# A change to a kernel

A Trainium2 kernel in Tile. Each change is traced through the code before it is run; then its result is given, and at the end why.

## The inputs

From the reference program:

~~~python
D_MODEL = 2048
BATCH = 1
SEQ = 512
DEPTH = 2
CONV_CH = 1024
CONV_GROUPS = 8
CONV_K = 31
MLA_HEADS = 8
QK_NOPE = 128
QK_ROPE = 64
V_HEAD = 128
Q_RANK = 512
KV_RANK = 512
ROPE_BASE = 10000.0
Q_BLOCK = 128
MLA_WIDTH = MLA_HEADS * V_HEAD
HGRN_HEADS = 16
HGRN_EXPAND = 128
HGRN_FDIM = HGRN_HEADS * HGRN_EXPAND
HGRN_HEAD_V = D_MODEL // HGRN_HEADS
HGRN_CHUNK = 64
EPS = 1e-6
N_EVEN = (DEPTH + 1) // 2
N_ODD = DEPTH // 2
EVEN_MIX = CONV_CH + MLA_WIDTH
EVEN_IN = 3 * CONV_CH + Q_RANK + KV_RANK + QK_ROPE + MLA_WIDTH
ODD_IN = 2 * HGRN_FDIM + 2 * D_MODEL
kernel_name = "hybrid_conv_mla_hgrn2_gated"
_drawn_inputs = setup_inputs
def setup_inputs(seed: int = 0) -> dict:
    key = jax.random.key(seed)
    ks = jax.random.split(key, 18)
    def nrm(k, shape, scale):
        return jax.random.normal(k, shape, jnp.float32) * scale
    def gain(k, shape):
        return 1.0 + 0.02 * jax.random.normal(k, shape, jnp.float32)
    return {
        "x": nrm(ks[0], (BATCH, SEQ, D_MODEL), 1.0),
        "ev_norm_g": gain(ks[1], (N_EVEN, D_MODEL)),
        "ev_w_in": nrm(ks[2], (N_EVEN, D_MODEL, EVEN_IN), D_MODEL ** -0.5),
        "conv_w": nrm(ks[3], (N_EVEN, CONV_K, CONV_CH), CONV_K ** -0.5),
        "conv_b": nrm(ks[4], (N_EVEN, CONV_CH), 0.02),
        "conv_ln_g": gain(ks[5], (N_EVEN, CONV_CH)),
        "conv_ln_b": nrm(ks[6], (N_EVEN, CONV_CH), 0.02),
        "mla_q_norm_g": gain(ks[7], (N_EVEN, Q_RANK)),
        "mla_w_uq": nrm(ks[8], (N_EVEN, Q_RANK, MLA_HEADS, QK_NOPE + QK_ROPE), Q_RANK ** -0.5),
        "mla_kv_norm_g": gain(ks[9], (N_EVEN, KV_RANK)),
        "mla_w_ukv": nrm(ks[10], (N_EVEN, KV_RANK, MLA_HEADS, QK_NOPE + V_HEAD), KV_RANK ** -0.5),
        "ev_w_out": nrm(ks[11], (N_EVEN, EVEN_MIX, D_MODEL), EVEN_MIX ** -0.5),
        "od_norm_g": gain(ks[12], (N_ODD, D_MODEL)),
        "od_w_in": nrm(ks[13], (N_ODD, D_MODEL, ODD_IN), D_MODEL ** -0.5),
        "hgrn_lb_logits": nrm(ks[14], (DEPTH, HGRN_FDIM), 0.5),
        "hgrn_norm_g": gain(ks[15], (N_ODD, HGRN_HEAD_V)),
        "od_w_out": nrm(ks[16], (N_ODD, D_MODEL, D_MODEL), D_MODEL ** -0.5),
        "final_norm_g": gain(ks[17], (D_MODEL,)),
    }
def setup_inputs(seed=0):
    import zlib
    import numpy as np
    out = dict(_drawn_inputs(seed))
    spreads = {}
    factors = {'ev_norm_g': 4.98,
     'conv_b': 12.136,
     'conv_ln_g': 27.148,
     'conv_ln_b': 27.199,
     'mla_q_norm_g': 8.0,
     'mla_kv_norm_g': 8.0,
     'od_norm_g': 8.511,
     'hgrn_norm_g': 37.979,
     'final_norm_g': 7.983}
    for name, (base, spread) in spreads.items():
        noise = np.random.default_rng([zlib.crc32(name.encode()), seed]).standard_normal(out[name].shape)
        drawn = base * np.exp(spread * noise) if base else spread * noise
        out[name] = __import__('jax').numpy.asarray(drawn.astype(out[name].dtype))
    for name, factor in factors.items():
        out[name] = (out[name] * factor).astype(out[name].dtype)
    return out
~~~

## The kernel

This version passes the check below.

~~~python
from contextlib import ExitStack
import concourse.bass as bass
import concourse.tile as tile
from concourse import mybir
from concourse._compat import with_exitstack
F32 = mybir.dt.float32
F32R = mybir.dt.float32r
BF16 = mybir.dt.bfloat16
U8 = mybir.dt.uint8
AF = mybir.ActivationFunctionType
ALU = mybir.AluOpType
AX = mybir.AxisListType
P = 128
S = 512
D = 2048
NK = 16
EPS = 1e-6
CONV_K = 31
QSCALE = 192 ** -0.5
NEG = -1e30
WARM = 11
AHEAD = 0
MAN = "PE"
N_WTILES = 288
LAST = 2 * N_WTILES - NK
V_EVG, V_ODG, V_FING = 0, 16, 32
V_CW = 48
V_CB = V_CW + 8 * CONV_K
V_LNG = V_CB + 8
V_LNB = V_LNG + 8
V_QG = V_LNB + 8
V_KVG = V_QG + 4
V_L0 = V_KVG + 4
V_L1 = V_L0 + 16
V_HG = V_L1 + 16
NV = V_HG + 1
STORES = [0, 4, 8, 12, 14, 16]
@with_exitstack
def trunk(ctx: ExitStack, tc: tile.TileContext, x, w, vec, cst, rope, msk, out, order):
    nc = tc.nc
    dve, act, pool, pe = nc.vector, nc.scalar, nc.gpsimd, nc.tensor
    ctx.enter_context(tc.manual_schedule(engines={getattr(mybir.EngineType, e) for e in MAN.split()}))
    cp = ctx.enter_context(tc.tile_pool(name="cp", bufs=1))
    hp = ctx.enter_context(tc.tile_pool(name="hp", bufs=1))
    rawp = ctx.enter_context(tc.tile_pool(name="rawp", bufs=3))
    wsp = ctx.enter_context(tc.tile_pool(name="wsp", bufs=4))
    sm = ctx.enter_context(tc.tile_pool(name="sm", bufs=4))
    tp = ctx.enter_context(tc.tile_pool(name="tp", bufs=2))
    ectx = ctx.enter_context(ExitStack())
    tpc = [ectx.enter_context(tc.tile_pool(name="tpc", bufs=2)), "c"]
    psm = ctx.enter_context(tc.tile_pool(name="psm", bufs=5, space=bass.MemoryType.PSUM))
    psx = ctx.enter_context(tc.tile_pool(name="psx", bufs=3, space=bass.MemoryType.PSUM))
    def ps_mm():
        return psm.tile([P, S], F32, name="mm", tag="mm")
    def ps_x():
        return psx.tile([P, S], F32, name="aux", tag="aux")
    def tmp(name="t", bufs=None):
        if name == "c":
            return tpc[0].tile([P, S], F32, name=name, tag=tpc[1])
        return tp.tile([P, S], F32, name=name, tag=name, bufs=bufs)
    chains = []
    def spawn(gen):
        chains.append(gen)
        return gen
    def tick():
        for g in list(chains):
            if next(g, chains) is chains:
                chains.remove(g)
    def finish(*gens):
        while any(g in chains for g in gens):
            for g in [g for g in chains if g in gens]:
                if next(g, chains) is chains:
                    chains.remove(g)
    nhalf = cp.tile([P, 4], F32, name="nhalf")
    pool.memset(nhalf, -0.5)
    warm = cp.tile([P, 4], F32, name="warm")
    act.activation(warm, nhalf, AF.Tanh)
    wz = cp.tile([P, S], BF16, name="wz", tag="rb")
    dve.memset(wz, 0.0)
    wps = ps_x()
    for _ in range(WARM):
        pe.matmul(wps, wz[:, 0:P], wz, start=True, stop=True)
    vs = cp.tile([P, NV], F32, name="vs")
    nc.scalar.dma_start(vs, vec)
    raws = []
    count = [0, 0]
    def prefetch(parts=1):
        raw = rawp.tile([P, 2 * S], F32, name="raw", tag="raw")
        n = 2 * S // parts
        for i in range(parts):
            nc.sync.dma_start(raw[:, i * n:(i + 1) * n], w[count[1]][:, i * n:(i + 1) * n])
            if i + 1 < parts:
                yield
        count[1] += 1
        raws.append(raw)
    ready = []
    def prepare():
        n = len(ready)
        if n % 2 == 0 and count[1] == n // 2:
            for _ in prefetch():
                pass
        src = raws[n // 2][:, (n % 2) * S:(n % 2 + 1) * S]
        if n >= LAST:
            t = htile(n - LAST)
        else:
            t = (wsp.tile([P, S], F32R, name="wh", tag="wh"), wsp.tile([P, S], F32R, name="wl", tag="wl"))
        split_plain(src, *t)
        ready.append(t)
    def next_quarter(key):
        order.append(key)
        n = count[0]
        count[0] = n + 1
        while len(ready) <= min(n + (AHEAD if n >= 16 else 0), 2 * N_WTILES - 1):
            prepare()
        return ready[n]
    def mm3(ps, a, b, asl, bsl, first, last):
        pe.matmul(ps, a[0][:, asl], b[0][:, bsl], start=first, stop=False)
        pe.matmul(ps, a[0][:, asl], b[1][:, bsl], start=False, stop=False)
        pe.matmul(ps, a[1][:, asl], b[0][:, bsl], start=False, stop=last)
    FULL = slice(0, S)
    def blocks(j):
        return slice(j * P, (j + 1) * P)
    def quarter(ps, wq, h, q, nk, sl=FULL):
        for j in range(4):
            k = 4 * q + j
            mm3(ps, wq, h[k], blocks(j), sl, k == 0, k == nk - 1)
    def dense(name, col, h, nk=NK):
        ps = ps_mm()
        for q in range(nk // 4):
            quarter(ps, next_quarter((name, col, q)), h, q, nk)
            tick()
        return ps
    def split_scaled(src, g, hi, lo):
        act.activation(hi, src, AF.Copy, scale=g)
        dve.scalar_tensor_tensor(out=lo, in0=src, scalar=g, in1=hi.bitcast(F32), op0=ALU.mult, op1=ALU.subtract)
    def split_plain(src, hi, lo):
        act.activation(hi, src, AF.Copy)
        dve.tensor_tensor(out=lo, in0=src, in1=hi.bitcast(F32), op=ALU.subtract)
    def add_square(src, acc, k, eng):
        if k == 0:
            act.activation(acc, src, AF.Square)
        else:
            t = tmp("c")[:, :acc.shape[-1]]
            act.activation(t, src, AF.Square)
            eng.tensor_tensor(out=acc, in0=acc, in1=t, op=ALU.add)
    def rstd_chain(acc, n, r, dst, delay=0, scale=None):
        accs = acc if isinstance(acc, tuple) else (acc,)
        nb = accs[0].shape[-1] // P
        for _ in range(delay):
            yield
        ps = ps_x()
        for b in range(nb):
            for i, a in enumerate(accs):
                pe.matmul(ps[:, b:b + 1], a[:, blocks(b)], ones[:, 0:1], start=i == 0, stop=i == len(accs) - 1)
        m = sm.tile([P, 4], F32, name="rm", tag="rm")
        dve.tensor_scalar(m[:, :nb], ps[:, 0:nb], 1.0 / n, EPS, op0=ALU.mult, op1=ALU.add)
        pool.tensor_tensor(out=r[:, :nb], in0=m[:, :nb], in1=nhalf[:, :nb], op=ALU.pow)
        if scale is not None:
            dve.tensor_scalar(r, r, scale, None, op0=ALU.mult)
        yield
        ps = ps_x()
        dg = tmp("c")
        for b in range(nb):
            dve.tensor_scalar(dg[:, blocks(b)], ident, r[:, b:b + 1], None, op0=ALU.mult)
        yield
        for b in range(nb):
            pe.matmul(ps[:, blocks(b)], ones, dg[:, blocks(b)], start=True, stop=True)
        if dst is not None:
            act.activation(dst, ps[:, :nb * P], AF.Copy)
        return ps
    def htile(k):
        return (hp.tile([P, S], F32R, name=f"hh{k}", tag=f"hh{k}"),
                hp.tile([P, S], F32R, name=f"hl{k}", tag=f"hl{k}"))
    def silu2(src, rb, dst):
        z = tmp("z")
        dve.tensor_tensor(out=z, in0=src, in1=rb, op=ALU.mult)
        t = tmp("th", bufs=1)
        act.activation(t, z, AF.Tanh, scale=0.5)
        dve.scalar_tensor_tensor(out=dst, in0=t, scalar=1.0, in1=z, op0=ALU.add, op1=ALU.mult)
        return dst
    acc = cp.tile([P, S], F32, name="acc", tag="acc")
    rb = cp.tile([P, S], F32, name="rb", tag="rb")
    r0 = cp.tile([P, 4], F32, name="r0", tag="r0")
    hT = []
    pcq = [ps_mm() for _ in range(4)]
    with tc.tile_pool(name="x0", bufs=1) as x0:
        xs = []
        def load_x(k, n):
            t = x0.tile([P, n * S], F32, name=f"x{k}")
            nc.sync.dma_start(t, x[:, k:k + n, :].rearrange("p a b -> p (a b)"))
            xs.extend(t[:, j * S:(j + 1) * S] for j in range(n))
        def h0(k):
            h = htile(k)
            split_scaled(xs[k], vs[:, V_EVG + k:V_EVG + k + 1], *h)
            hT.append(h)
        load_x(0, 1)
        pf = prefetch(2)
        next(pf)
        load_x(1, 1)
        load_x(2, 1)
        load_x(3, 1)
        next(pf, None)
        for k in (4, 8, 12):
            for _ in prefetch():
                pass
            load_x(k, 4)
        cs = cp.tile([P, 256], F32, name="cs")
        nc.sync.dma_start(cs, cst)
        mk = cp.tile([P, 512], U8, name="mk")
        mf = tmp("m", bufs=1)
        nc.sync.dma_start(mf, msk)
        pool.tensor_copy(mk, mf)
        ident = cs[:, 0:P]
        ones = cs[:, P:2 * P]
        rc0 = None
        for q in range(4):
            for j in range(4):
                if j == 0:
                    h0(4 * q)
                wq = next_quarter(("cq", j, q))
                if j == 0:
                    for i in range(1, 4):
                        h0(4 * q + i)
                quarter(pcq[j], wq, hT, q, NK)
                if j == 1:
                    for k in range(4 * q, 4 * q + 4):
                        add_square(xs[k], acc, k, pool)
                    if q == 3:
                        rc0 = spawn(rstd_chain(acc, D, r0, rb, delay=1))
                tick()
        finish(rc0)
    la = cp.tile([P, 16], F32, name="la")
    dve.tensor_tensor(out=la, in0=vs[:, V_L1:V_L1 + 16], in1=vs[:, V_L0:V_L0 + 16], op=ALU.subtract)
    act.activation(la, la, AF.Tanh, scale=0.5)
    dve.tensor_scalar(la, la, -0.25, 0.25, op0=ALU.mult, op1=ALU.add)
    nla = cp.tile([P, 16], F32, name="nla")
    dve.tensor_scalar(nla, la, -1.0, None, op0=ALU.mult)
    hgn = cp.tile([P, 1], F32, name="hgn")
    dve.tensor_scalar(hgn, vs[:, V_HG:V_HG + 1], -0.5, None, op0=ALU.mult)
    mix = {}
    em = ectx.enter_context(tc.tile_pool(name="em", bufs=1, reuse_waits="tile"))
    cwh = em.tile([P, 8 * CONV_K], F32, name="cwh")
    pool.tensor_scalar(cwh, vs[:, V_CW:V_CW + 8 * CONV_K], 0.5, None, op0=ALU.mult)
    identb = em.tile([P, P], BF16, name="identb")
    act.activation(identb, ident, AF.Copy)
    maskb = em.tile([P, P], BF16, name="maskb")
    pool.memset(maskb, 0.0)
    pool.affine_select(out=maskb, in_=maskb, pattern=[[-1, P]], compare_op=ALU.is_ge, fill=NEG, base=0,
                       channel_multiplier=1)
    dr = ctx.enter_context(tc.tile_pool(name="dr", bufs=1, space=bass.MemoryType.DRAM))
    mctx = ExitStack()
    mp = mctx.enter_context(tc.tile_pool(name="mp", bufs=1, reuse_waits="tile"))
    cr = mp.tile([P, S], F32, name="cr")
    sr = mp.tile([P, S], F32, name="sr")
    rk = mp.tile([P, S], F32, name="rk", tag="qnh")
    nc.scalar.dma_start(rk, rope[:, 2, :])
    nc.scalar.dma_start(cr, rope[:, 0, :])
    nc.scalar.dma_start(sr, rope[:, 1, :])
    def lowrank(name, gcol, a, ps, k):
        c = tmp("z")
        dve.tensor_tensor(out=c, in0=ps, in1=rb, op=ALU.mult)
        h = (mp.tile([P, S], F32R, name=f"{name}h{k}"), mp.tile([P, S], F32R, name=f"{name}l{k}"))
        split_scaled(c, vs[:, gcol + k:gcol + k + 1], *h)
        add_square(c, a, k, dve)
        return h
    aq = tmp("m", bufs=1)
    cq = [lowrank("cq", V_QG, aq, pcq[k], k) for k in range(4)]
    rq = cp.tile([P, 4], F32, name="rq")
    rqb = mp.tile([P, S], F32, name="rqb")
    cqc = spawn(rstd_chain(aq, 512, rq, rqb, 3, QSCALE))
    akv = mp.tile([P, S], F32, name="akv", tag="kTh")
    ckv = [lowrank("ckv", V_KVG, akv, dense("ckv", k, hT), k) for k in range(4)]
    rkv = cp.tile([P, 4], F32, name="rkv")
    rkvb = mp.tile([P, S], F32, name="rkvb")
    ckvc = spawn(rstd_chain(akv, 512, rkv, rkvb, 1))
    ps = dense("kpe", 0, hT)
    kp = tmp("z")
    dve.tensor_tensor(out=kp, in0=ps, in1=rb, op=ALU.mult)
    ta, tb = tmp("c"), tmp("th", bufs=1)
    dve.tensor_tensor(out=ta[0:64], in0=kp[0:64], in1=rk[0:64], op=ALU.mult)
    dve.tensor_tensor(out=tb[0:64], in0=kp[64:128], in1=rk[64:128], op=ALU.mult)
    kf = tmp("z")
    dve.tensor_tensor(out=kf[0:64], in0=ta[0:64], in1=tb[0:64], op=ALU.add)
    kpe = mp.tile([P, S], F32R, name="kpe")
    act.activation(kpe[0:64], kf[0:64], AF.Copy)
    dve.tensor_tensor(out=kpe[64:128], in0=kf[0:64], in1=kpe[0:64].bitcast(F32), op=ALU.subtract)
    finish(cqc, ckvc)
    dve.tensor_tensor(out=cr, in0=cr, in1=rqb, op=ALU.mult)
    dve.tensor_tensor(out=sr, in0=sr, in1=rqb, op=ALU.mult)
    def attention(h, vr, qpe, kT, qn, gate):
        j = h % 4
        prob = [None] * 4
        def scores(i):
            n = (i + 1) * P
            ib = blocks(i)
            ps = ps_x()
            mm3(ps[:, :n], qn, kT, ib, slice(0, n), True, False)
            pe.matmul(ps[:, :n], qpe[0][:, ib], kpe[:, :n], start=False, stop=False)
            pe.matmul(ps[:, :n], qpe[1][:, ib], kpe[:, :n], start=False, stop=False)
            pe.matmul(ps[:, ib], identb, maskb, start=False, stop=True)
            nm = sm.tile([P, 1], F32, name="nm", tag="nm")
            dve.tensor_reduce(nm, ps[:, :n], axis=AX.X, op=ALU.max, negate=True)
            pr = mp.tile([P, n], F32, name=f"pr{i}", tag=f"pr{i}")
            sn = sm.tile([P, 1], F32, name="sn", tag="sn")
            act.activation(pr, ps[:, :n], AF.Exp, bias=nm, accum_out=sn)
            rs = sm.tile([P, 1], F32, name="rs", tag="rs")
            dve.reciprocal(rs, sn)
            act.activation(pr, pr, AF.Copy, scale=rs)
            prob[i] = pr
        pts = [None] * 4
        def transposes(jb):
            pt = ps_x()
            n = (4 - jb) * P
            for i in range(jb, 4):
                pe.transpose(pt[:, blocks(i - jb)], prob[i][:, blocks(jb)], ident)
            pts[jb] = mp.tile([P, n], F32, name=f"pt{jb}", tag=f"pt{jb}")
            act.activation(pts[jb], pt[:, :n], AF.Copy)
        def av(po, jb):
            pe.matmul(po[:, jb * P:], vr[:, jb, blocks(j)], pts[jb], start=jb == 0, stop=jb == 3)
        yield
        scores(3)
        scores(2)
        yield
        scores(1)
        scores(0)
        yield
        yield
        transposes(0)
        transposes(1)
        yield
        po = ps_x()
        transposes(2)
        transposes(3)
        av(po, 0)
        av(po, 1)
        yield
        av(po, 2)
        av(po, 3)
        m = em.tile([P, S], F32, name=f"m{h % 2}", tag=f"m{h % 2}")
        dve.scalar_tensor_tensor(out=m, in0=po, scalar=0.5, in1=gate, op0=ALU.mult, op1=ALU.mult)
        mix[8 + h] = dr.tile([P, S], F32, name=f"b{h}")
        nc.gpsimd.dma_start(mix[8 + h], m)
    gates = {}
    tapping = [0]
    cbuf = [em, None]
    cm = [None]
    def mslot(c):
        return (em if c < 2 else cm[0]).tile([P, S], F32, name=f"m{c}", tag=f"m{c}")
    def conv(c, u):
        while tapping[0] != c:
            yield
        y = cbuf[c % 2].tile([P, S], F32, name="y", tag="y")
        w0 = c * CONV_K
        dve.tensor_scalar(y, u[:, 0:S], cwh[:, w0:w0 + 1], vs[:, V_CB + c:V_CB + c + 1], op0=ALU.mult, op1=ALU.add)
        for j in range(1, CONV_K):
            dve.scalar_tensor_tensor(out=y, in0=u[:, j:j + S], scalar=cwh[:, w0 + j:w0 + j + 1], in1=y,
                                     op0=ALU.mult, op1=ALU.add)
            if j % 2 == 0:
                yield
        tapping[0] += 1
        yield
        yield
        pt = ps_x()
        for b in range(4):
            pe.transpose(pt[:, blocks(b)], y[:, blocks(b)], ident)
        st = sm.tile([P, 4, 6], F32, name="st", tag="st")
        mv = sm.tile([P, 4, 2], F32, name="mv", tag="mv")
        for b in range(4):
            dve.bn_stats(st[:, b, :], pt[:, blocks(b)])
            dve.bn_aggr(mv[:, b, :], st[:, b, :])
        rs = sm.tile([P, 4], F32, name="rs4", tag="rs4")
        dve.tensor_scalar(rs, mv[:, :, 1], EPS, None, op0=ALU.add)
        pool.tensor_tensor(out=rs, in0=rs, in1=nhalf, op=ALU.pow)
        yield
        yn = tmp("z")
        for b in range(4):
            bs = blocks(b)
            dve.tensor_scalar(yn[:, bs], pt[:, bs], mv[:, b, 0:1], rs[:, b:b + 1], op0=ALU.subtract, op1=ALU.mult)
        yield
        pt = ps_x()
        for b in range(4):
            pe.transpose(pt[:, blocks(b)], yn[:, blocks(b)], ident)
        yy = tmp("m", bufs=1)
        act.activation(yy, pt, AF.Identity, scale=vs[:, V_LNG + c:V_LNG + c + 1],
                       bias=vs[:, V_LNB + c:V_LNB + c + 1])
        t = tmp("th", bufs=1)
        act.activation(t, yy, AF.Tanh, scale=0.5)
        while c not in gates:
            yield
        a = tmp("c")
        dve.scalar_tensor_tensor(out=a, in0=t, scalar=1.0, in1=yy, op0=ALU.add, op1=ALU.mult)
        m = mslot(c)
        dve.scalar_tensor_tensor(out=m, in0=a, scalar=0.25, in1=gates.pop(c), op0=ALU.mult, op1=ALU.mult)
        mix[c] = m
    def start_conv(c, pv, pg):
        v = tmp("c")
        dve.tensor_tensor(out=v, in0=pv, in1=rb, op=ALU.mult)
        z = tmp("z")
        dve.tensor_tensor(out=z, in0=pg, in1=rb, op=ALU.mult)
        t = tmp("th", bufs=1)
        act.activation(t, z, AF.Tanh, scale=0.5)
        u = cbuf[c % 2].tile([P, S + CONV_K - 1], F32, name="u", tag="u")
        pool.memset(u[:, :CONV_K - 1], 0.0)
        dve.scalar_tensor_tensor(out=u[:, CONV_K - 1:], in0=t, scalar=1.0, in1=v, op0=ALU.add, op1=ALU.mult)
        return spawn(conv(c, u))
    def conv_gate(c):
        g = tp.tile([P, S], F32, name="gate", tag="gate", bufs=2)
        gates[c] = silu2(dense("az", c, hT), rb, g)
    def split_tile(name, src):
        t = (mp.tile([P, S], F32R, name=name + "h", tag=name + "h"), mp.tile([P, S], F32R, name=name + "l", tag=name + "l"))
        split_plain(src, *t)
        return t
    att = None
    for g in range(2):
        p1 = dense("qx1", g, cq, nk=4)
        p2 = dense("qx2", g, cq, nk=4)
        t1, t2, t3, t4 = [mp.tile([P, S], F32, name=f"t{i}", tag=f"t{i}") for i in range(4)]
        dve.tensor_tensor(out=t1, in0=p1, in1=cr, op=ALU.mult)
        dve.tensor_tensor(out=t3, in0=p1, in1=sr, op=ALU.mult)
        dve.tensor_tensor(out=t2, in0=p2, in1=sr, op=ALU.mult)
        dve.tensor_tensor(out=t4, in0=p2, in1=cr, op=ALU.mult)
        pbz = dense("bz", 4 * g, hT)
        if att is not None:
            finish(att)
        wv = [next_quarter(("v", g, k)) for k in range(4)]
        vr = mp.tile([P, 4, S], F32, name="vr", tag="vr")
        for b in range(4):
            ps = ps_mm()
            for k in range(4):
                mm3(ps, ckv[k], wv[k], blocks(b), FULL, k == 0, k == 3)
            act.activation(vr[:, b, :], ps, AF.Copy, scale=rkv[:, b:b + 1])
        for j in range(4):
            h = 4 * g + j
            gate = silu2(pbz if j == 0 else dense("bz", h, hT), rb, tp.tile([P, S], F32, name="gate", tag="gate", bufs=2))
            ps = dense("k", h, ckv, nk=4)
            c = tmp("z")
            dve.tensor_tensor(out=c, in0=ps, in1=rkvb, op=ALU.mult)
            kT = split_tile("kT", c)
            ps = dense("qn", h, cq, nk=4)
            c = tmp("c")
            i = slice(32 * j, 32 * j + 32)
            dve.tensor_tensor(out=c[0:32], in0=t1[i], in1=t2[i], op=ALU.subtract)
            dve.tensor_tensor(out=c[32:64], in0=t3[i], in1=t4[i], op=ALU.add)
            act.activation(c[64:128], c[0:64], AF.Copy)
            qpe = split_tile("qp", c)
            c = tmp("z")
            dve.tensor_tensor(out=c, in0=ps, in1=rqb, op=ALU.mult)
            qn = split_tile("qn", c)
            att = spawn(attention(h, vr, qpe, kT, qn, gate))
            if h == 5:
                pv = dense("av", 0, hT)
                cvs = [start_conv(0, pv, dense("ag", 0, hT))]
    pv = dense("av", 1, hT)
    pg = dense("ag", 1, hT)
    finish(att)
    mctx.close()
    xp = ctx.enter_context(tc.tile_pool(name="xp", bufs=1, side="right", reuse_waits="tile"))
    xall = xp.tile([P, NK, S], F32, name="xall")
    xa = [xall[:, k, :] for k in range(NK)]
    def load_xa():
        for k in range(NK):
            nc.gpsimd.dma_start(xa[k], x[:, k, :])
            yield
    spawn(load_xa())
    def split_mix(pl, src):
        t = (pl.tile([P, S], F32R, name="mh", tag="mh"), pl.tile([P, S], F32R, name="ml", tag="ml"))
        split_plain(src, *t)
        return t
    def w_out(name, rows, cols, after=None):
        n = len(rows)
        ops = [mix[r] for r in rows]
        for c in cols:
            ps = ps_mm()
            for q in range(n // 4):
                quarter(ps, next_quarter((name, rows[4 * q], c)), ops, q, n)
                tick()
            dve.tensor_tensor(out=xa[c], in0=xa[c], in1=ps, op=ALU.add)
            if after is not None:
                after(c)
    acc1 = cp.tile([P, S], F32, name="acc", tag="acc")
    rb1 = cp.tile([P, S], F32, name="rb1", tag="rb")
    r1 = cp.tile([P, 4], F32, name="r1", tag="r0")
    h1 = []
    with ectx as cctx:
        cbuf[1] = cctx.enter_context(tc.tile_pool(name="cv", bufs=1, reuse_waits="tile"))
        sp = cctx.enter_context(tc.tile_pool(name="sp", bufs=8, reuse_waits="tile"))
        cm[0] = cctx.enter_context(tc.tile_pool(name="cm", bufs=1, reuse_waits="tile"))
        def split_rows(rows):
            for r in rows:
                t = mslot(2 + r % 6)
                nc.gpsimd.dma_start(t, mix[r])
                mix[r] = split_mix(sp, t)
                yield
        cvs.append(start_conv(1, pv, pg))
        spl = spawn(split_rows(range(8, 16)))
        b_rows = list(range(8, 16))
        for c in range(1, 8):
            if c > 1:
                pv = dense("av", c, hT)
                cvs.append(start_conv(c, pv, dense("ag", c, hT)))
            conv_gate(c - 1)
            if c > 1:
                finish(spl)
                w_out("ew", b_rows, range(2 * c - 4, 2 * c - 2))
        conv_gate(7)
        w_out("ew", b_rows, range(12, 16))
        for r in range(4):
            mix[r] = split_mix(sp, mix[r])
        w_out("ew", [0, 1, 2, 3], range(NK))
        finish(*cvs)
        def to_h1(c):
            h = htile(c)
            split_scaled(xa[c], vs[:, V_ODG + c:V_ODG + c + 1], *h)
            add_square(xa[c], acc1, c, pool)
            h1.append(h)
        for r in range(4, 8):
            mix[r] = split_mix(sp, mix[r])
        w_out("ew", [4, 5, 6, 7], range(NK), to_h1)
    hg = ctx.enter_context(tc.tile_pool(name="hg", bufs=1, reuse_waits="tile"))
    op_ = ctx.enter_context(tc.tile_pool(name="op", bufs=7, reuse_waits="tile"))
    tpc[:] = [hg, "pi"]
    c1 = spawn(rstd_chain(acc1, D, r1, rb1, 2))
    def hgt(name, shape=(P, S), tag=None):
        return hg.tile(list(shape), F32, name=name, tag=tag or name)
    at = hgt("at", (P, 4, P))
    pool.memset(at, 0.0)
    def blk(t_, half):
        return t_.rearrange("p (n c) -> p n c", c=8)[:, :, half * 4:half * 4 + 4]
    def to_at(ps, groups, cols, step, m, b0, nb, o):
        n = P // (4 * m)
        ng = len(groups)
        w = nb * m
        src = ps[:, :ng * 192].rearrange("p (g a n c) -> p g a n c", g=ng, a=2, n=n)[:, :, cols[0], :, cols[1] * m:
                                                                                     cols[1] * m + w]
        dst = at[:, groups[0]:groups[-1] + 1, :].rearrange("p g (n c) -> p g n c", c=4 * m)[:, :, :, b0 * m:b0 * m + w]
        msk_ = mk[:, None, o:o + n * w].broadcast_to([P, ng, n * w]).rearrange("p g (n c) -> p g n c", c=w)
        dve.copy_predicated(dst, msk_, src)
    def radix4(X, ks, t, m, ab, o):
        n = S // (4 * m)
        def v4(a):
            return a.rearrange("p (n b c) -> p n b c", b=4, c=m)
        def bc(a, k):
            return a[:, :, :, None].broadcast_to([P, n, k, m])
        x0, x1 = v4(X[:, 0, :]), v4(X[:, 1, :])
        dve.tensor_tensor(out=x1[:, :, 1:3, :], in0=x0[:, :, 2:4, :], in1=bc(t[:, :, 1:3], 2), op=ALU.mult)
        dve.tensor_tensor(out=x1[:, :, 3, :], in0=x1[:, :, 2, :], in1=t[:, :, 1:2].broadcast_to([P, n, m]), op=ALU.mult)
        pool.tensor_copy(ab[:, :, 0], t[:, :, 0])
        pool.tensor_copy(ab[:, :, 6], t[:, :, 3])
        dve.tensor_tensor(out=ab[:, :, 1], in0=t[:, :, 0], in1=t[:, :, 1], op=ALU.mult)
        dve.tensor_tensor(out=ab[:, :, 5], in0=t[:, :, 2], in1=t[:, :, 3], op=ALU.mult)
        dve.tensor_tensor(out=ab[:, :, 2], in0=ab[:, :, 1], in1=t[:, :, 2], op=ALU.mult)
        dve.tensor_tensor(out=ab[:, :, 4], in0=ab[:, :, 5], in1=t[:, :, 1], op=ALU.mult)
        dve.tensor_tensor(out=ab[:, :, 3], in0=ab[:, :, 1], in1=ab[:, :, 5], op=ALU.mult)
        yield
        for gg in ((0, 1), (2, 3)):
            ps = ps_x()
            for i, g in enumerate(gg):
                rhs = X[:, :, blocks(g)].rearrange("p a (n c) -> p a n c", c=4 * m)[:, :, :, m:]
                pe.matmul(ps[:, i * 192:(i + 1) * 192], ks[:, blocks(g)], rhs, start=True, stop=True)
            to_at(ps, gg, (0, 0), 0, m, 1, 3, o)
            to_at(ps, gg, (1, 0), 0, m, 2, 2, o + 96)
            to_at(ps, gg, (1, 2), 0, m, 3, 1, o + 160)
        dve.tensor_tensor(out=x0[:, :, 1:4, :], in0=x0[:, :, 1:4, :], in1=bc(ab[:, :, 0:3], 3), op=ALU.mult)
        k4 = v4(ks)
        dve.tensor_tensor(out=k4[:, :, 0:3, :], in0=k4[:, :, 0:3, :], in1=bc(ab[:, :, 4:7], 3), op=ALU.mult)
    vrows = [None]
    def hgrn(h, kn, q, gate):
        f = hgt("f")
        dve.tensor_scalar(f, kn, -(1.0 - 2.0 ** -24), 1.0, op0=ALU.max, op1=ALU.add)
        pi, xe = hgt("pi"), hgt("xe")
        f4 = f.rearrange("p (n c) -> p n c", c=4)
        pi4 = pi.rearrange("p (n c) -> p n c", c=4)
        xe4 = xe.rearrange("p (n c) -> p n c", c=4)
        pool.memset(xe4[:, :, 3], 1.0)
        pool.tensor_copy(pi4[:, :, 0], f4[:, :, 0])
        pool.tensor_copy(xe4[:, :, 2], f4[:, :, 3])
        for i in range(1, 4):
            dve.tensor_tensor(out=pi4[:, :, i], in0=pi4[:, :, i - 1], in1=f4[:, :, i], op=ALU.mult)
        for i in (1, 0):
            dve.tensor_tensor(out=xe4[:, :, i], in0=xe4[:, :, i + 1], in1=f4[:, :, i + 1], op=ALU.mult)
        yield
        rc = hgt("rc")
        dve.reciprocal(blk(rc, 0), blk(xe, 0))
        yield
        dve.reciprocal(blk(rc, 1), blk(pi, 1))
        yield
        qb = hgt("qb", tag="f")
        kb = rc
        dve.tensor_tensor(out=blk(qb, 0), in0=blk(q, 0), in1=blk(rc, 0), op=ALU.mult)
        dve.tensor_tensor(out=blk(qb, 1), in0=blk(q, 1), in1=blk(pi, 1), op=ALU.mult)
        dve.tensor_tensor(out=blk(kb, 0), in0=blk(kn, 0), in1=blk(xe, 0), op=ALU.mult)
        dve.tensor_tensor(out=blk(kb, 1), in0=blk(kn, 1), in1=blk(rc, 1), op=ALU.mult)
        dve.tensor_tensor(out=blk(xe, 0), in0=blk(xe, 0), in1=blk(pi, 1)[:, :, 3:4].broadcast_to([P, 64, 4]), op=ALU.mult)
        dve.tensor_tensor(out=blk(pi, 1), in0=blk(pi, 1), in1=blk(pi, 0)[:, :, 3:4].broadcast_to([P, 64, 4]), op=ALU.mult)
        X, ks = hgt("X", (P, 2, S)), hgt("ks")
        dve.tensor_tensor(out=X[:, 0, :], in0=q, in1=pi, op=ALU.mult)
        dve.tensor_tensor(out=ks, in0=kn, in1=xe, op=ALU.mult)
        yield
        ps = ps_x()
        for g in range(4):
            pe.matmul(ps[:, blocks(g)], kb[:, blocks(g)], qb[:, blocks(g)], start=True, stop=True)
        dve.copy_predicated(at, mk[:, None, 0:P].broadcast_to([P, 4, P]), ps.rearrange("p (g c) -> p g c", g=4))
        t8 = pi.rearrange("p (n b c) -> p n b c", b=4, c=8)[:, :, :, 7]
        ab = hgt("ab", (P, 16, 8))
        yield from radix4(X, ks, t8, 8, ab, P)
        yield
        t32 = ab.rearrange("p (n b) c -> p n b c", b=4)[:, :, :, 3]
        ab2 = hgt("ab2", (P, 4, 8))
        yield from radix4(X, ks, t32, 32, ab2, P + 192)
        yield
        yield
        vr = vrows[0][:, :, blocks(h % 4)]
        pt = ps_x()
        for g in range(3):
            pe.transpose(pt[:, blocks(g)], ks[:, blocks(g)], ident)
        kst = hgt("kst", tag="on")
        act.activation(kst[:, :3 * P], pt[:, :3 * P], AF.Copy)
        yield
        su = ps_x()
        for g in range(3):
            pe.matmul(su[:, blocks(g)], kst[:, blocks(g)], vr[:, g, :], start=True, stop=True)
        st = hgt("st", (P, 3 * P))
        act.activation(st[:, 0:P], su[:, 0:P], AF.Copy)
        for g in (1, 2):
            dve.scalar_tensor_tensor(out=st[:, blocks(g)], in0=st[:, blocks(g - 1)],
                                     scalar=ab2[:, g, 3:4], in1=su[:, blocks(g)], op0=ALU.mult, op1=ALU.add)
        yield
        po = ps_x()
        ss = sm.tile([P, 4], F32, name="ss", tag="ss")
        for g in range(4):
            pe.matmul(po[:, blocks(g)], at[:, g, :], vr[:, g, :], start=True, stop=g == 0)
            if g:
                pe.matmul(po[:, blocks(g)], X[:, 0, blocks(g)], st[:, blocks(g - 1)], start=False, stop=True)
        on = hgt("on")
        for g in range(4):
            act.activation(on[:, blocks(g)], po[:, blocks(g)], AF.Square, accum_out=ss[:, g:g + 1])
        rs = sm.tile([P, 4], F32, name="rs4", tag="rs4")
        dve.tensor_scalar(rs, ss, 1.0 / P, EPS, op0=ALU.mult, op1=ALU.add)
        pool.tensor_tensor(out=rs, in0=rs, in1=nhalf, op=ALU.pow)
        yield
        on = hgt("on")
        for g in range(4):
            act.activation(on[:, blocks(g)], po[:, blocks(g)], AF.Copy, scale=rs[:, g:g + 1])
        yield
        pt = ps_x()
        for g in range(4):
            pe.transpose(pt[:, blocks(g)], on[:, blocks(g)], ident)
        mm_ = tmp("m", bufs=1)
        dve.scalar_tensor_tensor(out=mm_, in0=pt, scalar=hgn[:, 0:1], in1=gate[0], op0=ALU.mult, op1=ALU.mult)
        mix[h] = split_mix(op_, mm_)
    def value_rows(g):
        ps = [ps_mm() for _ in range(4)]
        for k in range(NK):
            wq = next_quarter(("oi", g, k))
            for b in range(4):
                mm3(ps[b], h1[k], wq, blocks(b), FULL, k == 0, k == NK - 1)
            tick()
        finish(c1)
        vr = hgt("vr", (P, 4, S))
        for b in range(4):
            act.activation(vr[:, b, :], ps[b], AF.Copy, scale=r1[:, b:b + 1])
        vrows[0] = vr
    heads = []
    def head(h):
        ps = dense("oq", h, h1)
        q = hgt("q")
        dve.tensor_tensor(out=q, in0=ps, in1=rb1, op=ALU.mult)
        ps = dense("of", h, h1)
        z = tmp("z")
        dve.tensor_tensor(out=z, in0=ps, in1=rb1, op=ALU.mult)
        t = tmp("th", bufs=1)
        act.activation(t, z, AF.Tanh, scale=0.5)
        kn = hgt("kn")
        act.activation(kn, t, AF.Identity, scale=la[:, h:h + 1], bias=nla[:, h:h + 1])
        gate = []
        heads.append(spawn(hgrn(h, kn, q, gate)))
        ps = dense("og", h, h1)
        gate.append(silu2(ps, rb1, tp.tile([P, S], F32, name="gate", tag="gate", bufs=2)))
    for g in range(4):
        value_rows(g)
        if g in (1, 2):
            finish(*heads)
            w_out("ow", list(range(4 * g - 4, 4 * g)), range(NK))
        for h in range(4 * g, 4 * g + 4):
            head(h)
    w_out("ow", [8, 9, 10, 11], range(NK))
    finish(*heads)
    H = S // 2
    wl = [None] * NK
    ops = [mix[r] for r in range(12, 16)]
    def final(half, accs, delay):
        r2 = sm.tile([P, 4], F32, name="r2", tag="r2")
        hs = slice(half * H, half * H + H)
        row = yield from rstd_chain(accs, D, r2, None, delay)
        for c in range(NK):
            if half == 0 and c % 2 == 0:
                yield
            dve.tensor_tensor(out=xa[c][:, hs], in0=xa[c][:, hs], in1=row[:, :H], op=ALU.mult)
            if c + 1 in STORES:
                c0 = STORES[STORES.index(c + 1) - 1]
                nc.sync.dma_start(out[:, c0:c + 1, hs], xall[:, c0:c + 1, hs])
    fin = []
    for half in range(2):
        acc2 = cp.tile([P, S], F32, name="acc", tag=("acc", "rb")[half])[:, :H]
        for c in range(NK):
            if half == 0:
                wl[c] = next_quarter(("ow", 12, c))
            ps = ps_mm()[:, :H]
            sl = slice(half * H, half * H + H)
            quarter(ps, wl[c], ops, 0, 4, sl)
            dve.tensor_tensor(out=xa[c][:, sl], in0=xa[c][:, sl], in1=ps, op=ALU.add)
            if c < NK - 1:
                add_square(xa[c][:, sl], acc2, c, dve)
            else:
                last = tmp("z")[:, :H]
                add_square(xa[c][:, sl], last, 0, dve)
            act.activation(xa[c][:, sl], xa[c][:, sl], AF.Copy, scale=vs[:, V_FING + c:V_FING + c + 1])
            tick()
        fin.append(spawn(final(half, (acc2, last), 2 if half == 0 else 0)))
    finish(*fin)
def _constants():
    import numpy as np
    cst = np.zeros((P, 256), np.float32)
    cst[:, 0:P] = np.eye(P, dtype=np.float32)
    cst[:, P:] = 1.0
    inv = (np.float32(1.0) / (np.float32(10000.0) ** (np.arange(0, 64, 2, dtype=np.float32) / np.float32(64)))).astype(np.float32)
    ang = np.arange(S, dtype=np.float32)[:, None] * inv[None, :]
    c, s = np.cos(ang).astype(np.float32).T, np.sin(ang).astype(np.float32).T
    rope = np.stack([np.tile(c, (4, 1)), np.tile(s, (4, 1)), np.concatenate([c, c, -s, s], 0)], 1)
    msk = np.zeros((P, 512), np.float32)
    si, ti = np.arange(P)[:, None], np.arange(P)[None, :]
    msk[:, 0:P] = (si // 8 == ti // 8) & (si <= ti)
    o = P
    for m in (8, 32):
        for b0, nb, dist in ((1, 3, 1), (2, 2, 2), (3, 1, 3)):
            ok = (si // (4 * m) == ti // (4 * m)) & (si // m + dist == ti // m)
            cols = [t for t in range(P) if b0 <= t % (4 * m) // m < b0 + nb]
            msk[:, o:o + len(cols)] = ok[:, cols]
            o += len(cols)
    return cst, np.ascontiguousarray(rope), msk
def _per_feature(inp):
    import numpy as np
    vec = np.zeros((P, NV), np.float32)
    def put(col, v):
        v = np.asarray(v).reshape(-1, P)
        vec[:, col:col + v.shape[0]] = v.T
    put(V_EVG, inp["ev_norm_g"][0])
    put(V_ODG, inp["od_norm_g"][0])
    put(V_FING, inp["final_norm_g"])
    cw = np.asarray(inp["conv_w"])[0]
    for c in range(8):
        vec[:, V_CW + c * CONV_K:V_CW + (c + 1) * CONV_K] = cw[:, c * P:(c + 1) * P].T
    put(V_CB, inp["conv_b"][0])
    put(V_LNG, inp["conv_ln_g"][0])
    put(V_LNB, inp["conv_ln_b"][0])
    put(V_QG, inp["mla_q_norm_g"][0])
    put(V_KVG, inp["mla_kv_norm_g"][0])
    put(V_L0, inp["hgrn_lb_logits"][0])
    put(V_L1, inp["hgrn_lb_logits"][1])
    put(V_HG, inp["hgrn_norm_g"][0])
    return vec
def _weights(inp, order):
    import numpy as np
    ev, eo = np.asarray(inp["ev_w_in"])[0], np.asarray(inp["ev_w_out"])[0]
    od, oo = np.asarray(inp["od_w_in"])[0], np.asarray(inp["od_w_out"])[0]
    uq, ukv = np.asarray(inp["mla_w_uq"])[0], np.asarray(inp["mla_w_ukv"])[0]
    kpe = ev[:, 4096:4160]
    kpe = np.concatenate([kpe, kpe[:, 32:], kpe[:, :32]], 1)
    cols = {"av": (ev, 0), "ag": (ev, 1024), "az": (ev, 2048), "cq": (ev, 3072), "ckv": (ev, 3584), "kpe": (kpe, 0),
            "bz": (ev, 4160), "oq": (od, 0), "of": (od, 2048), "og": (od, 6144)}
    w = np.zeros((N_WTILES, P, 2, 4, P), np.float32)
    for n, (name, a, q) in enumerate(order):
        if name in cols:
            m, c0 = cols[name]
            b = m[q * 512:(q + 1) * 512, c0 + a * P:c0 + (a + 1) * P].reshape(4, P, P)
        elif name in ("ew", "ow"):
            m = eo if name == "ew" else oo
            b = m[a * P:a * P + 512, q * P:(q + 1) * P].reshape(4, P, P)
        elif name in ("qx1", "qx2"):
            c0 = 128 if name == "qx1" else 160
            b = uq[:, 4 * a:4 * a + 4, c0:c0 + 32].reshape(4, P, P)
        elif name == "qn":
            b = uq[:, a, :128].reshape(4, P, P)
        elif name == "k":
            b = ukv[:, a, :128].reshape(4, P, P)
        elif name == "oi":
            b = od[q * P:(q + 1) * P, 4096 + a * 512:4096 + a * 512 + 512].reshape(P, 4, P).transpose(1, 0, 2)
        else:
            b = ukv[q * P:(q + 1) * P, 4 * a:4 * a + 4, 128:].reshape(P, 4, P).transpose(1, 0, 2)
        w[n // 2, :, n % 2] = b.transpose(1, 0, 2)
    return w.reshape(N_WTILES, P, 2 * S)
def kernel(**inputs):
    import numpy as np
    import concourse.bacc as _bacc
    from concourse.bass_utils import run_bass_kernel_spmd as _run
    inp = {k: np.asarray(v) for k, v in inputs.items()}
    nc = _bacc.Bacc("TRN2", target_bir_lowering=False, num_devices=1)
    order = []
    def din(name, shape, dt=F32):
        return nc.dram_tensor(name, list(shape), dt, kind="ExternalInput").ap()
    args = [din("xT", (P, NK, S)), din("w", (N_WTILES, P, 2 * S)), din("vec", (P, NV)), din("cst", (P, 256)),
            din("rope", (P, 3, S)), din("msk", (P, 512))]
    out = nc.dram_tensor("out", [P, NK, S], F32, kind="ExternalOutput").ap()
    with tile.TileContext(nc) as tc:
        trunk(tc, *args, out, order)
    assert len(order) == 2 * N_WTILES
    cst, rope, msk = _constants()
    arrays = {"xT": np.ascontiguousarray(inp["x"][0].T.reshape(NK, P, S).transpose(1, 0, 2)),
              "w": _weights(inp, order), "vec": _per_feature(inp), "cst": cst, "rope": rope, "msk": msk}
    r = _run(nc, [arrays], core_ids=[0])
    o = np.asarray(r.results[0]["out"])
    return np.ascontiguousarray(o.transpose(2, 1, 0).reshape(1, S, D))
~~~

## The check

Each version is built for the chip and then run in the instruction-level simulator with its race detector on. The run must end, and the outputs must be finite and agree with the reference within bounds. A version can fail by a data race, a semaphore race, a deadlock, NaN or inf, wrong values, a read of memory that it has not written, or a refusal by the build. The simulator fills memory that was never written with NaN and refuses most reads of bytes that still belong to an earlier tile. Tile gives a tile its slot at its first write; tiles of one tag take their slots in the order in which the code first writes them, while other ready work may be reordered; a deadlock over slots is found when the kernel is built.

## Change 1, to the kernel above

~~~diff
--- before.py
+++ after.py
@@ -20,7 +20,7 @@
 NEG = -1e30
 WARM = 11
 AHEAD = 0
-MAN = "PE"
+MAN = "PE DVE"
 N_WTILES = 288
 LAST = 2 * N_WTILES - NK
 V_EVG, V_ODG, V_FING = 0, 16, 32
~~~

### Trace

1. One hunk: `MAN = "PE"` becomes `"PE DVE"`. It feeds `tc.manual_schedule(engines=...)`, so the set gains DVE. No shape, index, tag, operand or pool size changes. What moves is the order of the `dve` instructions.

2. Meaning of the set. PE is already listed, so its instructions stay in code order. With DVE listed, each `dve` call must also be issued in the order in which the Python traces it. ACT, Pool and the DMA queues keep their freedom. The Trainium skill's PSUM page gives VectorE a strict FIFO queue, so a Vector instruction at the head that waits holds every later one.

3. Question: can data be raced? The semaphores are still derived from the tile accesses, and a changed issue order removes no dependency. No operand changes either, so there is no new legality or partition question. These close. What remains is slots: a DVE first write that waits for a slot whose release needs DVE work later in code order.

4. Weight tiles. `prepare` writes `wh` by ACT and `wl` by `dve.tensor_tensor`, four slots each, with `AHEAD = 0`. Quarter n takes the slot of n-4, whose matmuls are traced before it. The four `wv` tiles fill exactly four slots and are read before the next request. This closes, but every PE quarter now depends on a DVE instruction in line.

5. Attention. It takes 7 resumptions and a middle head supplies 6 ticks, so head h ends on the first tick of head h+1. `kTh`, `pr0..3` and `pt0..3` are re-written after their old readers in code order. `gate` has two slots: gate h is read at that seventh resumption, before gate h+2 is written. This closes.

6. hgrn scratch. `hgrn` needs 14 resumptions: f; two reciprocals; qb/X/ks; four around the two `radix4` calls; an empty one; kst; su/st; po; on; and last `mix[h] = split_mix(op_, mm_)`. A head ticks 4 in `og`, then 4 in the next `oq` and 4 in `of`, 12 before the next spawn. Resumptions 13 and 14 run before the next head's 1 and 2 in each tick, and use none of `f`, `pi`, `xe`, `X` and `ks`. The one-slot tags `f`, `pi`, `xe`, `X` and `ks` have no old reader left by then. This closes.

7. Question: does `op_`, with `bufs=7`, hold enough `mh`/`ml` pairs? Rows 0..3 are consumed by `w_out` at g=1 and rows 4..7 at g=2. Rows 8..11 are consumed only by `w_out("ow", [8, 9, 10, 11], range(NK))`, after `head(15)`. Heads 12, 13 and 14 have finished by then. Live pairs: 8..14, which is seven. All slots are full.

8. Head 15 is spawned before its `og`, which gives resumptions 1 to 4. In that `w_out` n = 4, so each column has one quarter and one tick. Resumption 5 falls at c=0 and resumption 14 at c=9. Thus `split_mix` for row 15 is traced at c=9, inside the loop, as the eighth pair. Its slot must come from row 8, the earliest. Row 8 is read as `ops[0]` by the PE for every column up to c=15.

9. Follow the order at c=9. `split_plain` has ACT write `mh` of row 15 and DVE write `ml`. Both wait for row 8's pair, hence for the PE matmuls of c=10..15. In DVE code order, behind that `ml` write, stand `xa[9]`'s add, then the `wl` split of the quarter for c=10, and so on. That quarter is not among the last 16, so its `wl` comes from `wsp` through DVE. `quarter` at c=10 reads `wq[1]`, which is that `wl`.

10. The cycle: DVE `ml` of row 15, to release of row 8, to PE matmul at c=15, to PE at c=10, to DVE `wl` for c=10, which is queued behind `ml` of row 15. With DVE free, the `wl` splits and the adds go round the waiting `ml` write and the loop completes; that freedom is what the hunk removes. No ACT or Pool reordering can open it.

11. After that, `final` and the stores are never reached. The finding is a slot cycle, present on every schedule with DVE in code order, and the builder detects it while placing instructions. No numeric or race fault can be met earlier, because the build comes first. The forecast is a deadlock over `op_`'s seven slots.

Verdict before the run: it deadlocks (chance of passing: 4 in 100).

### Result

The version deadlocked.

~~~text
DeadlockException: Deadlock detected!
Tile u_4473 (needed by I-4474, InstMemset from kernel.py::403) is waiting for a slot of tag 'u' (without tag= or offset=, a tile's tag is its name) of pool 'em' (bufs=1); all of that tag's slots are held by u_3741.
Tile raw_3602 (needed by I-3603, InstDMACopy from kernel.py::91) is waiting for a slot of tag 'raw' (without tag= or offset=, a tile's tag is its name) of pool 'rawp' (bufs=3); all of that tag's slots are held by raw_3434, raw_3488, raw_3546.
Tile th_3427 (needed by I-3428, InstActivation from kernel.py::401) is waiting for a slot of tag 'th' (without tag= or offset=, a tile's tag is its name) of pool 'tp' (bufs=1); all of that tag's slots are held by th_3404.
Tile wh_3548 (needed by I-3550, InstActivation from kernel.py::137) is waiting for a slot of tag 'wh' (without tag= or offset=, a tile's tag is its name) of pool 'wsp' (bufs=4); all of that tag's slots are held by wh_3436, wh_3463, wh_3490, wh_3515.
Tile m4_3623 (needed by I-3624, InstDMACopy from kernel.py::491) is waiting for a slot of tag 'm4' (without tag= or offset=, a tile's tag is its name) of pool 'cm' (bufs=1); all of that tag's slots are held by m4_3457.
Tile m5_3648 (needed by I-3649, InstDMACopy from kernel.py::491) is waiting for a slot of tag 'm5' (without tag= or offset=, a tile's tag is its name) of pool 'cm' (bufs=1); all of that tag's slots are held by m5_3482.
Tile u_4109 (needed by I-4110, InstMemset from kernel.py::403) is waiting for a slot of tag 'u' (without tag= or offset=, a tile's tag is its name) of pool 'cv' (bufs=1); all of that tag's slots are held by u_3429.
If the tiles on a line above must be live at the same time, raise bufs= for their tag or give some of them another tag.
  line 804, in kernel: with tile.TileContext(nc) as tc:
~~~

## Trying a fix

`th_3427`, the Tanh tile of `start_conv(1)` (line 401), waits for the one `th` slot. Its holder `th_3404` is conv 0's Tanh tile, traced on the last tick of `dense("ag", 1)`. Its reader, the `a` write, is traced only after `gates[0]` exists. With DVE in code order, the `u` write of `start_conv(1)` needs `th_3427` and stands ahead of `a`: a cycle set off by `MAN = "PE DVE"`. The other lines follow. By the tick count, convs 5 and 6 repeat it against `silu2`. The repair must read `t` before the wait; writing into `yy` costs no slot. Steps 7 to 10 found a second cycle: row 15's pair meets `bufs=7` at c=9. It needs seven more yields, since an eighth pair costs scarce SBUF.

~~~diff
--- before.py
+++ after.py
@@ -386,10 +386,9 @@
         t = tmp("th", bufs=1)
         act.activation(t, yy, AF.Tanh, scale=0.5)
+        dve.scalar_tensor_tensor(out=yy, in0=t, scalar=1.0, in1=yy, op0=ALU.add, op1=ALU.mult)
         while c not in gates:
             yield
-        a = tmp("c")
-        dve.scalar_tensor_tensor(out=a, in0=t, scalar=1.0, in1=yy, op0=ALU.add, op1=ALU.mult)
         m = mslot(c)
-        dve.scalar_tensor_tensor(out=m, in0=a, scalar=0.25, in1=gates.pop(c), op0=ALU.mult, op1=ALU.mult)
+        dve.scalar_tensor_tensor(out=m, in0=yy, scalar=0.25, in1=gates.pop(c), op0=ALU.mult, op1=ALU.mult)
         mix[c] = m
     def start_conv(c, pv, pg):
@@ -642,4 +641,6 @@
         for g in range(4):
             act.activation(on[:, blocks(g)], po[:, blocks(g)], AF.Copy, scale=rs[:, g:g + 1])
+        for _ in range(7 if h == 15 else 0):
+            yield
         yield
         pt = ps_x()
~~~

The `th` reader now precedes every later `th` write in DVE order. `yy` keeps the single `m` slot until the gate product, and the next conv's `yy` is traced later. Head 15's resumption 14 becomes 21, past the sixteen ticks of `w_out`, so row 8's pair is released first. Values and space stay the same. In `final`, a Square tile waits for `dg` in tag `pi`, but its PE reader needs no blocked DVE work. A miscounted tick elsewhere is the remaining risk. Chance of passing: 85 in 100.

The patched version passed the check.

The pass bears out both mends together; it does not prove the `op_` hunk alone, nor was the patched version run on a chip. It cures the fault and keeps DVE in code order, giving up the overlap of head 15's last stage with `w_out`. "It needs seven more yields" is false: six put the split in c=15's tick, after row 8's last matmul is traced. "The repair must read `t` before the wait" is too strict: a second `th` slot would also let `th_3427` be written while `th_3404` is live, which is untested here. "scarce SBUF" is a guess; no total was counted. `bufs=8` is an untested alternative.

## Why change 1 failed

The deciding rule is the slot rule of the check together with step 2's code order: a Vector instruction may not depend on a slot whose release waits, directly or through other engines, for a Vector instruction traced behind it. The same lines stand in the passing kernel. There `MAN = "PE"` let conv 0's `a`, which does not read the gate, go ahead of the `u` write. Row 15's `ml` breaks the same rule through the PE: the slot's last matmul needs a `wl` queued behind `ml`.

On a chip. The build stops while the instructions are being ordered, so no program exists and nothing reaches a chip.

The trace in hindsight. The reported cause was missed, though the kind of failure was right. Steps 7 to 10 decided it, on the `op_` slots; the reported cycle is on `th`, in the conv phase, long before head 15. Step 2's rule was the right mechanism, but the one-slot `th` was never tested.

Step 5 is false in "head h ends on the first tick of head h+1": for heads 0 and 1 the six later ticks all fall in head h+1, so the seventh resumption is head h+2's first `bz` tick. Its finding for `gate` still holds, since gate h+2 is written after the seventh resumption.

Step 3 is too narrow in "a DVE first write that waits for a slot": the first write of `th_3427` is an ACT write, and the Vector `u` write that reads the tile is what holds up the queue.

The `op_` cycle recounts correctly (seven live pairs, row 15 split at c=9), but no run showed it by itself: the patched version mends it together with `th`. The result settles that the builder finds slot cycles.

To carry over. When an engine is added to `manual_schedule`, check each small-`bufs` tag for a tile whose release waits, directly or through other engines, for an instruction of that engine traced after one that depends on a later tile needing that slot, generator bodies that pause between write and read included.
